# MoE round tail: the last expert's rows added with one multi-bank vector instruction per token block, with PSUM declared as one tensor, new semaphore counts and an earlier router token copy

A Trainium2 kernel in raw Bass, reviewed for correctness before it was run.

## The reference

~~~python
import math
import jax, jax.numpy as jnp
from jax import lax
import numpy as np
D_MODEL = 1024
BATCH = 1
SEQ = 256
DEPTH = 2
DEC_BATCH = 8
DEC_SEQ = 4
PAST_LEN = 1024
PAGE_SIZE = 128
HG_HEADS = 4
HG_DIM = 128
HG_WIDTH = HG_HEADS * HG_DIM
SSM_HEADS = 8
SSM_HEAD_DIM = 64
SSM_WIDTH = SSM_HEADS * SSM_HEAD_DIM
SSM_GROUPS = 2
SSM_STATE = 128
SSM_CONV = 4
SSM_CONV_DIM = SSM_WIDTH + 2 * SSM_GROUPS * SSM_STATE
ATT_WINDOWS = (128, 512, 2048)
ATT_DILATIONS = (1, 4, 16)
ATT_N_GROUPS = 3
ATT_HEADS = 4
ATT_HEAD_DIM = 64
ATT_WIDTH = ATT_HEADS * ATT_HEAD_DIM
ATT_KEYS = 128
ATT_BLOCK = 128
ATT_SCALE = ATT_HEAD_DIM ** -0.5
SCAN_CHUNK = 64
OFF_HG = 0
OFF_SSM = OFF_HG + 4 * HG_WIDTH
OFF_ATT = OFF_SSM + SSM_WIDTH + SSM_CONV_DIM + SSM_HEADS
OFF_GATE = OFF_ATT + ATT_N_GROUPS * 3 * ATT_WIDTH
N_IN = OFF_GATE + 3 * D_MODEL
D_FF = 11 * D_MODEL // 4
N_EXPERTS = 8
TOP_K = 2
D_FF_EXPERT = 7 * D_MODEL // 2
N_DENSE = (DEPTH + 1) // 2
N_MOE = DEPTH // 2
EPS = 1e-6
kernel_name = 'hybrid_hgrn2_ssd_dilated_decoder_step'
def rms_norm(x, gain):
    xf = x.astype(jnp.float32)
    y = xf * lax.rsqrt(jnp.mean(xf * xf, axis=-1, keepdims=True) + EPS)
    return (y * gain.astype(jnp.float32)).astype(x.dtype)
def _pad_time(a, pad):
    return jnp.pad(a, [(0, 0), (0, pad)] + [(0, 0)] * (a.ndim - 2))
def _to_chunks(a, c):
    b, l = a.shape[:2]
    return jnp.moveaxis(a.reshape((b, l // c, c) + a.shape[2:]), 1, 0)
def _from_chunks(a):
    n, b, c = a.shape[:3]
    return jnp.moveaxis(a, 0, 1).reshape((b, n * c) + a.shape[3:])
def hgrn2_recurrence(q, k, logf, v, s0):
    L = q.shape[1]
    c = min(SCAN_CHUNK, L)
    pad = (-L) % c
    qs, ks, fs, vs = [_to_chunks(_pad_time(a.astype(jnp.float32), pad), c) for a in (q, k, logf, v)]
    causal = jnp.tril(jnp.ones((c, c), dtype=bool))
    def step(S, inp):
        qc, kc, fc, vc = inp
        G = jnp.cumsum(fc, axis=1)
        rel = jnp.where(causal[None, :, :, None, None], G[:, :, None] - G[:, None, :], -jnp.inf)
        attn = jnp.einsum('bthd,bshd,btshd->bhts', qc, kc, jnp.exp(rel))
        o = (jnp.einsum('bhts,bshv->bthv', attn, vc)
             + jnp.einsum('bthd,bhdv->bthv', qc * jnp.exp(G), S))
        g_last = G[:, -1]
        k_dec = kc * jnp.exp(g_last[:, None] - G)
        S = jnp.exp(g_last)[..., None] * S + jnp.einsum('bshd,bshv->bhdv', k_dec, vc)
        return S, o
    S, o = lax.scan(step, s0.astype(jnp.float32), (qs, ks, fs, vs))
    return _from_chunks(o)[:, :L], S
def ssd_recurrence(x, dt, a, bm, cm, h0):
    b, L, H, P = x.shape
    G, N = bm.shape[2], bm.shape[3]
    R = H // G
    c = min(SCAN_CHUNK, L)
    pad = (-L) % c
    x = x.reshape(b, L, G, R, P)
    dt = dt.reshape(b, L, G, R)
    xs, dts, bs, cs = [_to_chunks(_pad_time(t.astype(jnp.float32), pad), c) for t in (x, dt, bm, cm)]
    la = a.astype(jnp.float32).reshape(G, R)
    causal = jnp.tril(jnp.ones((c, c), dtype=bool))
    def step(h, inp):
        xc, dtc, bc, cc = inp
        cum = jnp.cumsum(dtc * la, axis=1)
        rel = jnp.where(causal[None, :, :, None, None], cum[:, :, None] - cum[:, None, :], -jnp.inf)
        cb = jnp.einsum('btgn,bsgn->btsg', cc, bc)
        w = cb[..., None] * jnp.exp(rel) * dtc[:, None]
        y = jnp.einsum('btsgr,bsgrp->btgrp', w, xc)
        y = y + jnp.einsum('btgn,bgrpn->btgrp', cc, h) * jnp.exp(cum)[..., None]
        c_last = cum[:, -1]
        w_in = jnp.exp(c_last[:, None] - cum) * dtc
        h = jnp.exp(c_last)[..., None, None] * h + jnp.einsum('bsgrp,bsgn,bsgr->bgrpn', xc, bc, w_in)
        return h, y
    h, y = lax.scan(step, h0.astype(jnp.float32).reshape(b, G, R, P, N), (xs, dts, bs, cs))
    y = _from_chunks(y)[:, :L].reshape(b, L, H, P)
    return y, h.reshape(b, H, P, N)
def causal_dwconv(prefix, u, w, bias):
    L = u.shape[1]
    full = jnp.concatenate([prefix.astype(u.dtype), u], axis=1)
    y = bias
    for j in range(SSM_CONV):
        y = y + full[:, j:j + L] * w[j]
    return y, full[:, -(SSM_CONV - 1):]
def dilated_attention_prompt(q, k, v, dil):
    b, L, H, D = q.shape
    M = L // dil
    P = min(ATT_BLOCK, M)
    Mp = -(-M // P) * P
    nb = Mp // P
    def classes(a):
        return jnp.pad(a.reshape(b, M, dil, H, D), ((0, 0), (0, Mp - M), (0, 0), (0, 0), (0, 0)))
    def band(a):
        ap = jnp.pad(a, ((0, 0), (P, 0), (0, 0), (0, 0), (0, 0)))
        prev = ap[:, :Mp].reshape(b, nb, P, dil, H, D)
        cur = ap[:, P:].reshape(b, nb, P, dil, H, D)
        return jnp.concatenate([prev, cur], axis=2)
    qb = classes(q).reshape(b, nb, P, dil, H, D)
    kb = band(classes(k))
    vb = band(classes(v)).astype(jnp.float32)
    s = jnp.einsum('bnqrhd,bnkrhd->bnrhqk', qb, kb, preferred_element_type=jnp.float32) * ATT_SCALE
    iq = jnp.arange(P)[:, None]
    ik = jnp.arange(2 * P)[None, :]
    dist = P + iq - ik
    blk = jnp.arange(nb)[:, None, None]
    valid = (dist >= 0) & (dist <= ATT_KEYS) & (blk * P - P + ik >= 0)
    s = jnp.where(valid[None, :, None, None], s, -jnp.inf)
    m = jnp.max(s, axis=-1, keepdims=True)
    p = jnp.exp(s - m)
    den = jnp.sum(p, axis=-1, keepdims=True)
    o = jnp.einsum('bnrhqk,bnkrhd->bnqrhd', p, vb) / jnp.transpose(den, (0, 1, 4, 2, 3, 5))
    lse = jnp.transpose((m + jnp.log(den))[..., 0], (0, 1, 4, 2, 3))
    o = o.reshape(b, Mp, dil, H, D)[:, :M].reshape(b, L, H, D)
    lse = lse.reshape(b, Mp, dil, H)[:, :M].reshape(b, L, H)
    return o, lse
def dilated_attention_sample(q, k, v, buf, dil):
    wb, S = buf.shape[1], q.shape[1]
    keys = jnp.concatenate([buf[:, :, 0].astype(k.dtype), k], axis=1)
    vals = jnp.concatenate([buf[:, :, 1].astype(v.dtype), v], axis=1)
    idx = wb + jnp.arange(S)[:, None] - dil * jnp.arange(ATT_KEYS + 1)[None, :]
    valid = idx >= 0
    idx = jnp.maximum(idx, 0)
    kg = keys[:, idx]
    vg = vals[:, idx].astype(jnp.float32)
    s = jnp.einsum('bshd,bsjhd->bshj', q, kg, preferred_element_type=jnp.float32) * ATT_SCALE
    s = jnp.where(valid[None, :, None, :], s, -jnp.inf)
    m = jnp.max(s, axis=-1, keepdims=True)
    p = jnp.exp(s - m)
    den = jnp.sum(p, axis=-1, keepdims=True)
    o = jnp.einsum('bshj,bsjhd->bshd', p, vg) / den
    return o, (m + jnp.log(den))[..., 0]
def token_mixers(h, lb, w_in, hg_norm, conv_w, conv_b, dt_bias, a_log, d_skip, ssm_norm,
                 q_norm, k_norm, w_out_hg, w_out_ssm, w_out_att, w_o,
                 hg_s0, ssm_h0, conv_prefix, kv_bufs):
    b, L, _ = h.shape
    proj = h @ w_in
    hq, hf, hi, hg = jnp.split(proj[..., OFF_HG:OFF_SSM], 4, axis=-1)
    heads = lambda t: t.reshape(b, L, HG_HEADS, HG_DIM)
    fgate = lb + (1.0 - lb) * jax.nn.sigmoid(hf.astype(jnp.float32))
    o_hg, s_hg = hgrn2_recurrence(heads(jax.nn.silu(hq)), heads(1.0 - fgate),
                                  heads(jnp.log(fgate)), heads(hi), hg_s0)
    y_hg = (rms_norm(o_hg, hg_norm) * jax.nn.silu(heads(hg).astype(jnp.float32)))
    y_hg = y_hg.reshape(b, L, HG_WIDTH).astype(h.dtype)
    ssm = proj[..., OFF_SSM:OFF_ATT]
    z = ssm[..., :SSM_WIDTH]
    xbc = ssm[..., SSM_WIDTH:SSM_WIDTH + SSM_CONV_DIM]
    dt_raw = ssm[..., SSM_WIDTH + SSM_CONV_DIM:]
    xbc_c, conv_state = causal_dwconv(conv_prefix, xbc, conv_w, conv_b)
    xbc_c = jax.nn.silu(xbc_c)
    gn = SSM_GROUPS * SSM_STATE
    xs = xbc_c[..., :SSM_WIDTH].reshape(b, L, SSM_HEADS, SSM_HEAD_DIM)
    bm = xbc_c[..., SSM_WIDTH:SSM_WIDTH + gn].reshape(b, L, SSM_GROUPS, SSM_STATE)
    cm = xbc_c[..., SSM_WIDTH + gn:].reshape(b, L, SSM_GROUPS, SSM_STATE)
    dt = jax.nn.softplus(dt_raw.astype(jnp.float32) + dt_bias.astype(jnp.float32))
    a = -jnp.exp(a_log.astype(jnp.float32))
    y, s_ssm = ssd_recurrence(xs, dt, a, bm, cm, ssm_h0)
    y = y + d_skip.astype(jnp.float32)[:, None] * xs.astype(jnp.float32)
    y_ssm = rms_norm(y.reshape(b, L, SSM_WIDTH) * jax.nn.silu(z.astype(jnp.float32)), ssm_norm)
    y_ssm = y_ssm.astype(h.dtype)
    att = proj[..., OFF_ATT:OFF_GATE].reshape(b, L, ATT_N_GROUPS, 3, ATT_HEADS, ATT_HEAD_DIM)
    outs, lses, new_kv = [], [], []
    for g in range(ATT_N_GROUPS):
        qg = rms_norm(att[:, :, g, 0], q_norm[g])
        kg = rms_norm(att[:, :, g, 1], k_norm[g])
        vg = att[:, :, g, 2]
        if kv_bufs is None:
            o, lse = dilated_attention_prompt(qg, kg, vg, ATT_DILATIONS[g])
            keep = min(ATT_WINDOWS[g], L)
            new_kv.append(jnp.stack([kg, vg], axis=2)[:, L - keep:])
        else:
            o, lse = dilated_attention_sample(qg, kg, vg, kv_bufs[g], ATT_DILATIONS[g])
            new_kv.append(jnp.stack([kg, vg], axis=2))
        outs.append(o)
        lses.append(lse)
    wts = jax.nn.softmax(jnp.stack(lses), axis=0)
    y_att = jnp.sum(wts[..., None] * jnp.stack(outs), axis=0)
    y_att = y_att.reshape(b, L, ATT_WIDTH).astype(h.dtype)
    gates = jax.nn.sigmoid(proj[..., OFF_GATE:].astype(jnp.float32)).reshape(b, L, 3, D_MODEL)
    mixed = (gates[:, :, 0] * (y_hg @ w_out_hg)
             + gates[:, :, 1] * (y_ssm @ w_out_ssm)
             + gates[:, :, 2] * (y_att @ w_out_att))
    out = mixed.astype(h.dtype) @ w_o
    return out, (s_hg, s_ssm, conv_state, new_kv[0], new_kv[1], new_kv[2])
def swiglu(h, w_up, w_down):
    g, u = jnp.split(h @ w_up, 2, axis=-1)
    return (jax.nn.silu(g) * u) @ w_down
def moe_swiglu(h, w_router, w_up, w_down):
    logits = jnp.einsum('bld,de->ble', h, w_router, preferred_element_type=jnp.float32)
    top_v, top_i = lax.top_k(logits, TOP_K)
    top_w = jax.nn.softmax(top_v, axis=-1)
    combine = jnp.sum(top_w[..., None] * jax.nn.one_hot(top_i, N_EXPERTS, dtype=jnp.float32), axis=-2)
    out = jnp.zeros(h.shape, jnp.float32)
    for e in range(N_EXPERTS):
        out = out + combine[..., e:e + 1] * swiglu(h, w_up[e], w_down[e])
    return out.astype(h.dtype)
def setup_inputs(seed: int = 0) -> dict:
    key = jax.random.key(seed)
    ks = iter(jax.random.split(key, 40))
    f32 = jnp.float32
    nrm = lambda shape, scale: scale * jax.random.normal(next(ks), shape, f32)
    gain = lambda shape: 1.0 + 0.02 * jax.random.normal(next(ks), shape, f32)
    kv_shape = lambda w: (DEPTH, DEC_BATCH, min(w, PAST_LEN), 2, ATT_HEADS, ATT_HEAD_DIM)
    dt0 = jnp.exp(jax.random.uniform(next(ks), (DEPTH, SSM_HEADS), f32, math.log(1e-3), math.log(0.1)))
    dt_bias = dt0 + jnp.log(-jnp.expm1(-dt0))
    a_log = jnp.log(jax.random.uniform(next(ks), (DEPTH, SSM_HEADS), f32, 1.0, 16.0))
    return {
        'x_prompt': nrm((BATCH, SEQ, D_MODEL), 1.0),
        'x_sample': nrm((DEC_BATCH, DEC_SEQ, D_MODEL), 1.0),
        'state_hgrn': nrm((DEPTH, DEC_BATCH, HG_HEADS, HG_DIM, HG_DIM), 0.5),
        'state_ssm': nrm((DEPTH, DEC_BATCH, SSM_HEADS, SSM_HEAD_DIM, SSM_STATE), 0.3),
        'state_conv': nrm((DEPTH, DEC_BATCH, SSM_CONV - 1, SSM_CONV_DIM), 1.0),
        'cache_kv_w128': nrm(kv_shape(ATT_WINDOWS[0]), 1.0),
        'cache_kv_w512': nrm(kv_shape(ATT_WINDOWS[1]), 1.0),
        'cache_kv_w2048': nrm(kv_shape(ATT_WINDOWS[2]), 1.0),
        'w_in': nrm((DEPTH, D_MODEL, N_IN), D_MODEL ** -0.5),
        'mix_norm': gain((DEPTH, D_MODEL)),
        'hgrn_lb_logits': nrm((DEPTH, HG_WIDTH), 1.0),
        'hgrn_norm': gain((DEPTH, HG_DIM)),
        'ssm_conv_w': nrm((DEPTH, SSM_CONV, SSM_CONV_DIM), SSM_CONV ** -0.5),
        'ssm_conv_b': nrm((DEPTH, SSM_CONV_DIM), 0.02),
        'ssm_dt_bias': dt_bias,
        'ssm_a_log': a_log,
        'ssm_d': gain((DEPTH, SSM_HEADS)),
        'ssm_norm': gain((DEPTH, SSM_WIDTH)),
        'att_q_norm': gain((DEPTH, ATT_N_GROUPS, ATT_HEAD_DIM)),
        'att_k_norm': gain((DEPTH, ATT_N_GROUPS, ATT_HEAD_DIM)),
        'w_out_hgrn': nrm((DEPTH, HG_WIDTH, D_MODEL), HG_WIDTH ** -0.5),
        'w_out_ssm': nrm((DEPTH, SSM_WIDTH, D_MODEL), SSM_WIDTH ** -0.5),
        'w_out_att': nrm((DEPTH, ATT_WIDTH, D_MODEL), ATT_WIDTH ** -0.5),
        'w_o': nrm((DEPTH, D_MODEL, D_MODEL), D_MODEL ** -0.5),
        'ffn_norm': gain((DEPTH, D_MODEL)),
        'w_ffn_up': nrm((N_DENSE, D_MODEL, 2 * D_FF), D_MODEL ** -0.5),
        'w_ffn_down': nrm((N_DENSE, D_FF, D_MODEL), D_FF ** -0.5),
        'w_router': nrm((N_MOE, D_MODEL, N_EXPERTS), D_MODEL ** -0.5),
        'w_moe_up': nrm((N_MOE, N_EXPERTS, D_MODEL, 2 * D_FF_EXPERT), D_MODEL ** -0.5),
        'w_moe_down': nrm((N_MOE, N_EXPERTS, D_FF_EXPERT, D_MODEL), D_FF_EXPERT ** -0.5),
    }
def reference(x_prompt, x_sample, state_hgrn, state_ssm, state_conv, cache_kv_w128, cache_kv_w512,
              cache_kv_w2048, w_in, mix_norm, hgrn_lb_logits, hgrn_norm, ssm_conv_w, ssm_conv_b,
              ssm_dt_bias, ssm_a_log, ssm_d, ssm_norm, att_q_norm, att_k_norm, w_out_hgrn, w_out_ssm,
              w_out_att, w_o, ffn_norm, w_ffn_up, w_ffn_down, w_router, w_moe_up, w_moe_down):
    lb_soft = jax.nn.softmax(hgrn_lb_logits.astype(jnp.float32), axis=0)
    lb_table = jnp.cumsum(lb_soft, axis=0) - lb_soft[0]
    def run(x, layer_state):
        new_states = []
        for l in range(DEPTH):
            hg_s0, ssm_h0, conv_prefix, kv_bufs = layer_state(l, x.shape[0], x.dtype)
            h = rms_norm(x, mix_norm[l])
            mix_out, st = token_mixers(h, lb_table[l], w_in[l], hgrn_norm[l], ssm_conv_w[l], ssm_conv_b[l],
                                       ssm_dt_bias[l], ssm_a_log[l], ssm_d[l], ssm_norm[l],
                                       att_q_norm[l], att_k_norm[l], w_out_hgrn[l], w_out_ssm[l],
                                       w_out_att[l], w_o[l], hg_s0, ssm_h0, conv_prefix, kv_bufs)
            x = x + mix_out
            h = rms_norm(x, ffn_norm[l])
            if l % 2 == 0:
                x = x + swiglu(h, w_ffn_up[l // 2], w_ffn_down[l // 2])
            else:
                x = x + moe_swiglu(h, w_router[l // 2], w_moe_up[l // 2], w_moe_down[l // 2])
            new_states.append(st)
        return x, [jnp.stack(f) for f in zip(*new_states)]
    def fresh_state(l, b, dtype):
        return (jnp.zeros((b, HG_HEADS, HG_DIM, HG_DIM), jnp.float32),
                jnp.zeros((b, SSM_HEADS, SSM_HEAD_DIM, SSM_STATE), jnp.float32),
                jnp.zeros((b, SSM_CONV - 1, SSM_CONV_DIM), dtype),
                None)
    def cached_state(l, b, dtype):
        return (state_hgrn[l], state_ssm[l], state_conv[l],
                (cache_kv_w128[l], cache_kv_w512[l], cache_kv_w2048[l]))
    y_prompt, (p_hgrn, p_ssm, p_conv, p_kv128, p_kv512, p_kv2048) = run(x_prompt, fresh_state)
    y_sample, (s_hgrn, s_ssm, s_conv, s_kv128, s_kv512, s_kv2048) = run(x_sample, cached_state)
    return (y_prompt, y_sample, p_hgrn, p_ssm, p_conv, p_kv128, p_kv512, p_kv2048,
            s_hgrn, s_ssm, s_conv, s_kv128, s_kv512, s_kv2048)
_drawn_inputs = setup_inputs
def setup_inputs(seed=0):
    import zlib
    import numpy as np
    out = dict(_drawn_inputs(seed))
    spreads = {}
    factors = {'hgrn_norm': 2.814, 'ssm_d': 2.881, 'att_q_norm': 7.192, 'att_k_norm': 3.927}
    for name, (base, spread) in spreads.items():
        noise = np.random.default_rng([zlib.crc32(name.encode()), seed]).standard_normal(out[name].shape)
        drawn = base * np.exp(spread * noise) if base else spread * noise
        out[name] = __import__('jax').numpy.asarray(drawn.astype(out[name].dtype))
    for name, factor in factors.items():
        out[name] = (out[name] * factor).astype(out[name].dtype)
    return out
~~~

## The kernel before

This version passed the check below.

Parts that the change does not touch are left out, as marked.

~~~python
from contextlib import ExitStack
import concourse.bass as bass
from concourse import mybir
F32 = mybir.dt.float32
I32 = mybir.dt.int32
U32 = mybir.dt.uint32
ALU = mybir.AluOpType
ACT = mybir.ActivationFunctionType
AX = mybir.AxisListType
P = 128
D = 1024
KT = D // P
TP, DB, DS = 256, 8, 4
TS = DB * DS
T = TP + TS
DEPTH = 2
HH, SH, AH = 4, 8, 4
AG = 3
CONV = 4
TAIL = CONV - 1
NEXP = 8
FF = 11 * D // 4
FE = 7 * D // 2
NDT = FF // P
EPS = 1e-6
NEG = -1e30
LN_MIN = 1e-19
SCALE = 64 ** -0.5
OFF_SSM = 4 * HH * P
OFF_DT = OFF_SSM + 512 + 1024
OFF_ATT = OFF_DT + SH
N_IN = OFF_ATT + AG * 3 * 256 + 3 * D
BLK = [(0, 128), (128, 128), (256, 32)]
LEVELS = [1, 2, 4, 8, 16, 32, 64, 128]
PADW = TAIL + TP
PADT = PADW + DB * (TAIL + DS)
CW = PADT - TAIL
SLAB = 2048
RING = 4
ESLAB = 4608
MRING = 7
CAP = 96
OFF_END = 8192.0
TT = CAP // 32
FA, FB = 512, 384
V_MIX, V_FFN, V_CW, V_CB, V_SN, V_HN, V_LB, V_QN, V_KN, V_N = 0, 8, 16, 48, 56, 60, 61, 65, 68, 71
NS_HG, NS_SSM, NS_AG, NS_OUT, NS_WO = 8, 6, 21, 5, 4
N_PROJ = 2 * (NS_HG + NS_SSM + NS_AG)
AT_VTOK, AT_LEVEL, AT_SAME, AT_DT, AT_KD, AT_CTAIL, AT_HG_ST, AT_TOKC = 14, 19, 20, 27, 35, 36, 37, 39
AT_HEAD, AT_QK, AT_HG_MEAN = (38, 40, 43, 45), (42, 49, 62), 47
AT_XTOK, AT_BTOK, AT_EVENT, AT_SSM_ST, AT_STATE, AT_SSM_MEAN, AT_KV = 50, 51, 52, 54, (55, 58, 61, 64), 67, 69
QK_BANKS = ((4, 0, 2, 1), (0, 1, 2, 4), (0, 1, 2, 3))
GATE0 = 46
NKEY = 128 + 4 * 128 + 4 * 64 + AG * TS
NS_MIX = NS_HG + NS_SSM + NS_AG + NS_OUT + NS_WO
NS_DUP, NS_DDN = NDT, 2 * KT
NS_DENSE = NS_DUP + NS_DDN
SIG_MAX = 2.0 ** 62
PER = dict(
# ... lines 60 to 71 left out
FFN_PER = dict(f_gained=8, f_squared=8, f_summed=1, f_rstd=1, f_ready=8)
def hybrid_decoder(nc, x_prompt, x_sample, state_hgrn, state_ssm, state_conv, cache_kv_w128, cache_kv_w512,
# ... lines 74 to 77 left out
                   s_hgrn, s_ssm, s_conv, s_kv128, s_kv512, s_kv2048):
    ctx = ExitStack()
    with ctx:
        def sb(name, shape, dt=F32):
            return ctx.enter_context(nc.sbuf_tensor(name, shape, dt))
        def sem(name):
            return ctx.enter_context(nc.semaphore(name))
# ... lines 85 to 113 left out
        G = view(arena, A0, 4, T)
# ... lines 115 to 176 left out
        first_pick = view(arena, 5376, TT, CAP)
        xrow = [xT[:, :, :].rearrange("p k t -> p (k t)")[:, D * b:D * b + D] for b in range(2)]
        xrow.append(view(arena, 5888, D))
        ylo = [eslot[0][:, 0:D], eslot[0][:, D:2 * D], eslot[1][:, 0:D]]
        yhi = [eslot[0][:, 2 * D:3 * D], eslot[0][:, 3 * D:4 * D], eslot[1][:, D:2 * D]]
# ... lines 182 to 194 left out
        two = lambda i: view(arena, 10236 + 6 * i, 3, 2)
        order2, first_slot, rank2, near, place, weight2, masked = (two(i) for i in range(7))
        slot_row = two(7).bitcast(I32)
        hi_7, hi_at = arena[:, 10284:10287], arena[:, 10287:10290]
# ... lines 199 to 210 left out
        PT = [[arena[:, 17664:18048], arena[:, 18048:18432]], [arena[:, 18432:18816], over[:, 4736:5120]]]
# ... lines 212 to 220 left out
        own_row = sb("own_row", [P, 2, 4 * DS])
        amask = sb("amask", [P, 2, 3 * P])
        smask = sb("smask", [P, P])
        rmask = sb("rmask", [P, DS])
        nmask = sb("nmask", [P, AG * TS])
        hmask = sb("hmask", [P, 2 * AH])
        tmask = sb("tmask", [P, 2 * DS])
        reset = sb("reset", [P, T])
        iota = sb("iota", [P, P])
        steps = sb("steps", [P, 5 * T])
        dts = steps[0:SH, :].rearrange("p (i t) -> p i t", i=5)
        cum_below = steps[32:32 + SH, 2 * T:3 * T]
        hg = [view(arena, 2688, TT, KT, 32), view(steps, 0, TT, KT, 32)]
        last_cols = [view(arena, 10368, T), view(arena, 10368 + T, T), view(steps, KT * CAP, T)]
        kb_far = [v[:, 5:7, :] for v in whole] + [view(steps, 0, 2, 256), view(over, 1280, 2, 256)]
        vecs = sb("vecs", [P, DEPTH, V_N])
        lb = sb("lb", [P, DEPTH, 2, 4])
        hv = sb("hv", [SH, DEPTH, 3])
        wdt = sb("wdt", [P, KT, SH])
        dskip = sb("dskip", [P, DEPTH, 4])
        ep = sb("ep", [P, 4, TS])
        col = sb("col", [P, 40])
        eps = sb("eps", [P, 1])
        lbe = sb("lbe", [P, DEPTH, 4])
        bank = [ctx.enter_context(nc.psum_tensor(f"bank{i}", [P, 512], F32)) for i in range(8)]
        signals = {name: sem(name) for name in PER | FFN_PER}
        raised = dict.fromkeys(PER | FFN_PER, 0)
        def at(name, L, k=1):
            return signals[name], L * PER[name] + k
        def at_norm(name, L, which, k=1):
            if which == 0:
                return at(name, L, k)
            return signals[FFN_NAME[name]], k
        def norm_signal(name, which):
            return FFN_NAME[name] if which else name
        FFN_NAME = dict(x_gained="f_gained", x_squared="f_squared", x_summed="f_summed", rstd_ready="f_rstd", h_ready="f_ready")
        def up(name):
            raised[name] += 1
            return signals[name], 1
        bank_filled = [sem(f"bank_filled{i}") for i in range(8)]
        bank_drained = [sem(f"bank_drained{i}") for i in range(8)]
        slab_in = [sem(f"slab_in{i}") for i in range(RING)]
        st_out = sem("st_out")
        ident_ready, consts_ready, vecs_in, x_in = map(sem, ("ident_ready", "consts_ready", "vecs_in", "x_in"))
        lb_ready, wdt_in, cstate_in, stored = map(sem, ("lb_ready", "wdt_in", "cstate_in", "stored"))
        s0_in = [sem(f"s0_in{i}") for i in range(2)]
        h0_in = [sem(f"h0_in{i}") for i in range(2)]
        conv_out, kv_out = [0] * DEPTH, [0] * DEPTH
        up_exp, a_ready, lb_exp = map(
# ... lines 270 to 428 left out
        for b in range(3):
            for k in range(2):
                job(("xrow", b, k), ((5, 6), (7, 3), (0, 1))[b][k])
        def filled(key):
            b, n = jobs[key]
# ... lines 434 to 439 left out
        KEY_BUFFER = [0, 1, 2, 0, 1, 2, 0, 1]
        VALUE_BUFFER = [6, 2, 0, 1, 3, 4, 7, 5]
# ... lines 442 to 488 left out
        xslots = nc.dram_tensor("xslots", (NEXP * CAP, D), F32).ap()
        yslots = nc.dram_tensor("yslots", (NEXP * CAP, D), F32).ap()
# ... lines 491 to 496 left out
        LOOP = dict(m_slab=21, m_exp=2 * TT, m_gated=2 * TT, m_hid=2 * TT, m_hidT=2 * TT, m_y=2)
        loop_signals = {name: sem(name) for name in LOOP}
        loop_raised = dict.fromkeys(LOOP, 0)
        (w_router_in, rounds_ready, dve_loop, top_apart, top_exp, chosen_ready, router_x, router_sq, token_rstd) = map(
            sem, ("w_router_in", "rounds_ready", "dve_loop", "top_apart", "top_exp", "chosen_ready", "router_x",
                  "router_sq", "token_rstd"))
        (x_seeded, tok_half0, tok_half1, slots_ready, x_scattered, x_here, y_out, y_added, out_stored,
         wait_passed) = map(
            sem, ("x_seeded", "tok_half0", "tok_half1", "slots_ready", "x_scattered", "x_here", "y_out", "y_added",
                  "out_stored", "wait_passed"))
        router_summed = sem("router_summed")
        tok_scaled, picked, gathered, first_here, row_turned, last_picked, last_turned, last_copied, last_rows = map(
            sem, ("tok_scaled", "picked", "gathered", "first_here", "row_turned", "last_picked", "last_turned",
                  "last_copied", "last_rows"))
        rows_back = sem("rows_back")
        NDVE = 11
# ... lines 513 to 519 left out
        def advance(eng, *names):
            for name in names:
                eng.sem_inc(loop_signals[name], LOOP[name])
        eslabs = []
        for part in ("A", "B"):
# ... lines 525 to 529 left out
        PERSLOT = len(eslabs) // MRING
# ... lines 531 to 543 left out
        def _(sp):
# ... lines 545 to 562 left out
            def load_cache(L, which, b):
# ... lines 564 to 569 left out
                for e in range(2):
                    sp.dma_start(kb_far[i][64 * e:64 * e + 64], c2048[:, e:4:2, which, :]).then_inc(k_in[i], 16)
            for b, (t0, n) in enumerate(BLK):
                src = x_prompt[0, t0:t0 + n, :] if t0 < TP else x_sample.rearrange("b i d -> (b i) d")
                sp.dma_start(arena[0:n, b * D:(b + 1) * D], src).then_inc(x_in, 16)
# ... lines 575 to 666 left out
            sp.dma_start(wr, w_router[0].rearrange("(k p) e -> p k e", p=P)).then_inc(w_router_in, 16)
            weights_until(len(slabs))
            up_v = w_moe_up[0].rearrange("e (k p) n -> p e k n", p=P)
            down_v = w_moe_down[0].rearrange("e (k p) n -> p e k n", p=P)
            end = sp.alloc_register("sp_rounds")
            with sp.Fori(0, end) as r:
                for e in range(NEXP):
                    it = expert(r, e)
                    for n, (kind, k0, nk) in enumerate(eslabs):
                        if n >= MRING:
                            sp.wait_ge(*eslab_used(it, n - MRING))
                        else:
                            sp.wait_ge(*eslab_used(it - 1, n - MRING + len(eslabs)))
                        if kind == "d":
                            src = down_v[:, e, k0:k0 + nk, :]
                        else:
                            w = 4 * (FA if kind[1] == "A" else FB)
                            col0 = (FE if kind[0] == "u" else 0) + (0 if kind[1] == "A" else 4 * FA)
                            src = up_v[:, e, k0:k0 + nk, col0:col0 + w]
                        sp.dma_start(eslab_view(n), src).then_inc(slab_here[n % MRING], 16)
                    if e == 1:
                        load_rounds(sp, end)
                for b, (t0, n) in enumerate(BLK):
                    dst = y_prompt[0, t0:t0 + n, :] if t0 < TP else y_sample.rearrange("b i d -> (b i) d")
                    sp.wait_ge(y_added, 18 * r + 10 + 4 * b)
                    sp.dma_start(dst, xrow[b][0:n, :]).then_inc(out_stored, 16)
            sp.wait_ge(stored, 16 * stores[0])
            sp.wait_ge(st_out, 16 * 2 * DEPTH)
            for i in range(2):
                sp.wait_ge(s0_in[i], 16 * 4 * DEPTH)
                sp.wait_ge(h0_in[i], 16 * 4 * DEPTH)
        @block.gpsimd
        def _(pool):
            count = [0]
            def step(ins):
                count[0] += 1
                ins.then_inc(pool_order, 1)
                pool.wait_ge(pool_order, count[0])
            def say(ins, name, L, k=1):
                ins.then_inc(*up(name))
                pool.wait_ge(*at(name, L, k))
            gp = nc.gpsimd
            step(gp.memset(ident[:, :], 0.0))
            gp.affine_select(out=ident[:, :], in_=ident[:, :], compare_op=ALU.not_equal, fill=1.0, base=0,
                             pattern=[[-1, P]], channel_multiplier=1).then_inc(ident_ready, 1)
            pool.wait_ge(ident_ready, 1)
            step(gp.memset(ones[:, :], 1.0))
            step(gp.memset(eps[:, :], EPS))
            step(gp.memset(pairs[:, :], 0.0))
# ... lines 716 to 821 left out
            with pool.Fori(0, end) as r:
                pool.wait_ge(slots_ready, r + 1)
                pool.wait_ge(tok_scaled, 3 * r + 3)
                pool.sem_inc(wait_passed, 1)
                for b, (t0, n) in enumerate(BLK):
                    for k in range(2):
                        put_rows(xslots, slot_row[0:n, b, k:k + 1], htok[0:n, b, :]).then_inc(x_scattered, 16)
# ... lines 829 to 831 left out
                pool.wait_ge(*lat("m_slab", last, 16))
                pool.sem_inc(wait_passed, 1)
                for b, (t0, n) in enumerate(BLK):
                    get_rows(ylo[b][0:n, :], slot_row[0:n, b, 0:1], yslots).then_inc(rows_back, 16)
                    get_rows(yhi[b][0:n, :], slot_early[0:n, b:b + 1], yslots).then_inc(rows_back, 16)
        @block.tensor
        def _(pe):
# ... lines 839 to 841 left out
            def open_bank(key):
# ... lines 843 to 845 left out
                if n > 0:
                    pe.wait_ge(bank_drained[b], n)
                return bank[b]
            def close_bank(ins, key):
                ins.then_inc(bank_filled[jobs[key][0]], 1)
# ... lines 851 to 1046 left out
            def ssd_b_rows(L):
                for b in range(2):
                    yield from token_rows(("btok", L, b), xs, b, (4, 5))
                for g in range(2):
                    acc = open_bank(("cb", L, g))
                    B, C = xs[:, 4 + g, :], xs[:, 6 + g, :]
# ... lines 1053 to 1348 left out
            def mixer(L):
# ... lines 1350 to 1418 left out
                for s in range(NS_WO):
                    w = take_slab(KT, 256)
                    for i in range(2):
# ... lines 1422 to 1428 left out
                        if L == DEPTH - 1 and s == 0 and i == 0:
                            pe.sem_inc(loop_signals["m_slab"], 2)
                        m = 2 * s + i
                        if L == DEPTH - 1 and m > 0:
# ... lines 1433 to 1436 left out
            def router_tile(m):
# ... lines 1438 to 1441 left out
                pe.wait_ge(router_x, m + 1)
                for b, (t0, n) in enumerate(BLK):
                    ins = put(acc[0:n, 8 * b:8 * b + 8], hT[:, m, t0:t0 + n], wr[:, m, :], m == 0 and b == 0,
                              m == KT - 1 and b == 2)
                if m == KT - 1:
                    close_bank(ins, ("logits", 0))
                for b, (t0, n) in enumerate(BLK):
                    key = ("htok", b, m // 4)
                    rows = open_bank(key) if m % 4 == 0 else psum(key)
# ... lines 1451 to 1483 left out
            pe.wait_ge(x_in, 48)
            for b, (t0, n) in enumerate(BLK):
                for k in range(2):
                    acc = open_bank(("xin", b, k))
# ... lines 1488 to 1500 left out
            def turn_rows(b):
                t0, n = BLK[b]
                for k in range(2):
                    acc = open_bank(("xrow", b, k))
                    for i in range(4):
                        ins = turn(acc[0:n, P * i:P * i + P], xT[:, 4 * k + i, t0:t0 + n])
                    close_bank(ins, ("xrow", b, k))
            sums = open_bank(("sums", 0))
            pe.wait_ge(router_summed, KT - 1)
            for b, (t0, n) in enumerate(BLK):
                ins = put(sums[0:n, b:b + 1], xsq[:, 0, t0:t0 + n], ones[:, 0:1], b == 0, b == 2)
            close_bank(ins, ("sums", 0))
            pe.wait_ge(*drained(("wo", 1, KT - 1)))
            pe.sem_inc(loop_signals["m_slab"], LOOP["m_slab"] - 18)
            turn_rows(0)
            turn_rows(1)
            acc = open_bank(("rank", 0))
            pe.wait_ge(chosen_ready, 1)
            for b, (t0, n) in enumerate(BLK):
                for c in range(b + 1):
                    rows = P if c < b else n
                    to = ones[0:P, 0:n] if c < b else causal[0:n, 0:n]
                    put(acc[0:n, 8 * b:8 * b + 8], to, chosen[0:rows, c, :], b == 0, False)
            for b, (t0, n) in enumerate(BLK):
                ins = put(acc[0:1, 32:32 + NEXP], ones[0:n, 0:1], chosen[0:n, b, :], False, b == 2)
            close_bank(ins, ("rank", 0))
# ... lines 1527 to 1532 left out
            with pe.Fori(0, end) as r:
# ... lines 1534 to 1536 left out
                for k in range(KT):
                    for b, (t0, n) in enumerate(BLK):
                        for q in range(4):
                            ins = put(bank[first_bank[k // 4]][32 * q:32 * q + 32, CAP * (k % 4):CAP * (k % 4) + CAP],
                                      htokv[0:n, b, q, 32 * k:32 * k + 32], first_pick[0:n, b, :], b == 0, b == 2)
                    if k % 4 == 3:
                        ins.then_inc(gathered, 1)
                for b in range(3):
                    for k in range(2):
                        pe.wait_ge(*drained(("xrow", b, k)))
                for e in range(NEXP):
                    it = expert(r, e)
                    def turn_last(b):
                        for tb, (t0, nt) in enumerate(BLK):
                            ins = turn(bank[y_bank[b % 2]][:, t0:t0 + nt], last_pick[0:nt, tb, b, :])
                        ins.then_inc(last_turned, 1)
                    def slab_product(n, out):
# ... lines 1554 to 1557 left out
                        for i in range(nk):
                            k = k0 + i
                            strips = w[:, i, :].rearrange("p (j q c) -> p q j c", q=4, c=32)
                            for b in range(TT):
                                for q in range(4):
                                    acc = bank[out[b]][32 * q:32 * q + 32, 0:f].rearrange("t (j c) -> t j c", c=32)
                                    ins = put(acc, hg[e % 2][:, b, k, :], strips[:, q], k == 0, k == KT - 1)
                        ins.then_inc(*lup("m_slab"))
                    def slab_down(n):
# ... lines 1567 to 1569 left out
                        for i in range(4):
                            t = 4 * c + i
                            for b in range(TT):
                                for o in range(4):
                                    ins = put(bank[y_bank[b // 2]][32 * o:32 * o + 32, 256 * (b % 2):256 * (b % 2) + 256],
                                              hidT[:, b, t, :], w[:, i, 256 * o:256 * o + 256],
                                              t == 0 and b % 2 == 0, t == 27)
# ... lines 1577 to 1588 left out
                            pe.wait_ge(*lat("m_y", it - 1, 2))
                            pe.wait_ge(last_picked, 3 * r + 3)
                            turn_last(0)
                            turn_last(1)
                        if e == NEXP - 1 and n == 7:
                            pe.wait_ge(last_copied, 3 * r + 1)
                            turn_last(2)
                    pe.wait_ge(*lat("m_gated", it, TT))
                    for n in range(8, 11):
                        slab_product(n, gate_bank)
                    pe.wait_ge(*lat("m_hid", it, TT))
                    for n in range(11, 14):
                        slab_product(n, up_bank)
                    if e == NEXP - 1:
                        pe.wait_ge(last_copied, 3 * r + 3)
                    pe.wait_ge(*lat("m_y", it - 1, 2))
                    pe.wait_ge(*lat("m_hidT", it, TT))
                    for n in range(14, 21):
                        slab_down(n)
                        if n == 17:
                            pe.wait_ge(*lat("m_hidT", it, 2 * TT))
                    if e == 0:
                        load_rounds(pe, end)
                for tb, (t0, nt) in enumerate(BLK):
                    if tb == 2:
                        pe.wait_ge(y_added, 18 * r + 10)
                        pe.sem_inc(wait_passed, 1)
                    for b in range(TT):
                        if tb == 0 and b != 1:
                            pe.wait_ge(*lat("m_y", expert(r, NEXP - 1), 1 + b // 2))
                        for o in range(4):
                            rows = slice(32 * o, 32 * o + 32)
                            acc = bank[(o, 4 + o, o)[tb]][0:nt, 256 * (tb // 2):256 * (tb // 2) + 256]
                            ins = put(acc, last_cols[b][rows, t0:t0 + nt], yb[rows, b, :], b == 0, b == TT - 1)
                    ins.then_inc(last_rows, 1)
        @block.scalar
        def _(act):
            count = [0]
            def step(ins):
                count[0] += 1
                ins.then_inc(act_order, 1)
                act.wait_ge(act_order, count[0])
            def say(ins, name, L, k=1):
                ins.then_inc(*up(name))
                act.wait_ge(*at(name, L, k))
            def say_norm(ins, name, L, which, k=1):
                ins.then_inc(*up(norm_signal(name, which)))
                act.wait_ge(*at_norm(name, L, which, k))
            def empty(ins, key):
                ins.then_inc(bank_drained[jobs[key][0]], 1)
                act.wait_ge(*drained(key))
            def fn(out, in_, f, **kw):
                return nc.scalar.activation(out, in_, f, **kw)
            def copy_out(out, key, src):
                act.wait_ge(*filled(key))
                empty(fn(out, src, ACT.Copy), key)
            def halve_out(out, key, src):
                act.wait_ge(*filled(key))
                empty(fn(out, src, ACT.Copy, scale=0.5), key)
            def features_mean(L, which):
# ... lines 1649 to 1745 left out
            def attention(L):
                act.wait_ge(*at("ssm_done", L))
                for g in range(AG):
                    for b, (t0, n) in enumerate(BLK):
                        key = ("kvtok", L, g, b)
                        copy_out(kvtok[0:n, b, g, :], key, psum(key)[0:n, :])
# ... lines 1752 to 1913 left out
            for L in range(DEPTH):
# ... lines 1915 to 1927 left out
                for k, src in enumerate((ssm_dt_bias, ssm_a_log, ssm_d)):
                    act.dma_start(hv[:, L, k:k + 1], src[L].rearrange("(h a) -> h a", a=1)).then_inc(vecs_in, 16)
            for b, (t0, n) in enumerate(BLK):
                for k in range(2):
                    key = ("xin", b, k)
# ... lines 1933 to 1936 left out
                key = ("vecs", L)
                act.wait_ge(*filled(key))
                step(fn(vecs[:, L, 0:V_CW], psum(key)[:, 0:V_CW], ACT.Copy))
                step(fn(vecs[:, L, V_CW:V_SN], psum(key)[:, V_CW:V_SN], ACT.Copy, scale=0.5))
                empty(fn(vecs[:, L, V_SN:V_N], psum(key)[:, V_SN:V_N], ACT.Copy), key)
            for L in range(DEPTH):
                mixer(L)
                if L == 0:
                    dense(L)
            def token_copies(half):
                for b, (t0, n) in enumerate(BLK):
                    key = ("htok", b, half)
                    act.wait_ge(*filled(key))
                    out = htokv[0:n, b, :, P * half:P * half + P].rearrange("t g (k f) -> t k g f", k=4)
                    src = psum(key)[0:n, :].rearrange("t (k g f) -> t k g f", k=4, g=4)
                    ins = fn(out, src, ACT.Copy)
                    ins.then_inc((tok_half0, tok_half1)[half], 1)
                    act.wait_ge((tok_half0, tok_half1)[half], b + 1)
                    act.sem_inc(bank_drained[jobs[key][0]], 1)
            for m in range(KT):
                act.wait_ge(*drained(("wo", 1, m)))
                ins = fn(xsq[:, m, :], xT[:, m, :], ACT.Square)
                ins.then_inc(router_sq, 1)
                act.wait_ge(router_sq, m + 1)
                if m == 5:
                    token_copies(0)
            step(fn(t_ln[:, 0:1], eps[:, :], ACT.Ln))
            key = ("sums", 0)
            act.wait_ge(*filled(key))
            step(fn(t_ln[:, 0:2], psum(key)[:, 0:2], ACT.Ln, scale=1.0 / D, bias=eps[:, :]))
            empty(fn(t_ln[0:TS, 2:3], psum(key)[0:TS, 2:3], ACT.Ln, scale=1.0 / D, bias=eps[0:TS, :]), key)
            ins = fn(t_rstd, t_ln, ACT.Exp, scale=-0.5)
            ins.then_inc(token_rstd, 1)
            token_copies(1)
            act.wait_ge(token_rstd, 1)
            act.wait_ge(top_apart, 1)
            ins = fn(rw[:, 0, :], rw[:, 0, :], ACT.Exp)
            ins.then_inc(top_exp, 1)
            act.wait_ge(top_exp, 1)
            act.wait_ge(*filled(("xrow", 2, 1)))
            for b, (t0, n) in enumerate(BLK):
                for k in range(2):
                    key = ("xrow", b, k)
                    copy_out(xrow[b][0:n, 512 * k:512 * k + 512], key, psum(key)[0:n, :])
            advance(act, "m_exp", "m_y")
            end = act.alloc_register("act_rounds")
            def load_rows(e):
                for q, src in enumerate(slots_of(xslots, e)):
                    act.dma_start(hraw[32 * q:32 * q + 32, :].rearrange("p (b c) -> p b c", b=TT), src).then_inc(x_here, 16)
# ... lines 1986 to 1988 left out
            with act.Fori(0, end) as r:
                for i in range(2):
                    act.wait_ge(gathered, 2 * r + i + 1)
                    fn(hg[0][:, :, 4 * i:4 * i + 4, :].rearrange("p f k t -> p k f t"),
                       bank[(2, 4)[i]][:, 0:4 * CAP].rearrange("p (k f t) -> p k f t", k=4, f=TT), ACT.Copy
                       ).then_inc(first_here, 1)
                for b, (t0, n) in enumerate(BLK):
                    fn(htok[0:n, b, :], htok[0:n, b, :], ACT.Copy, scale=pick_scale[0:n, b:b + 1]).then_inc(tok_scaled, 1)
                act.wait_ge(tok_scaled, 3 * r + 3)
                act.sem_inc(wait_passed, 1)
                act.wait_ge(x_scattered, 96 * (r + 1))
                load_rows(1)
                for e in range(NEXP):
                    it = expert(r, e)
                    def gate_exp(part):
# ... lines 2004 to 2006 left out
                        for b in range(TT):
                            fn(ex[:, b, :], bank[b][:, 0:f], ACT.Tanh, scale=0.5).then_inc(*lup("m_exp"))
                    if 0 < e < NEXP - 1:
                        act.wait_ge(row_turned, 7 * r + e)
                        load_rows(e + 1)
                    gate_exp("A")
                    if e == NEXP - 1:
                        for b in range(TT):
                            act.wait_ge(last_turned, 3 * r + b + 1)
                            fn(last_cols[b], bank[6 + b % 2][:, 0:T], ACT.Copy).then_inc(last_copied, 1)
                    gate_exp("B")
                    if e == 0:
                        load_rounds(act, end)
                    act.wait_ge(*lat("m_slab", it, done_after["d"]))
                    yf = yb.rearrange("p b n -> p (b n)")
                    fn(yf[:, 0:512], bank[6][:, :], ACT.Copy).then_inc(*lup("m_y"))
                    fn(yf[:, 512:768], bank[7][:, 0:256], ACT.Copy).then_inc(*lup("m_y"))
                    if e < NEXP - 1:
                        act.wait_ge(*lat("m_y", it, 2))
# ... lines 2026 to 2028 left out
        def _(dve):
# ... lines 2030 to 2337 left out
            def sample_rows(L):
                near, far = ("sS", L, 0), ("sS", L, 1)
                dve.wait_ge(*filled(far))
                def by_residue(v):
                    return v.rearrange("p (r k) -> p r k", r=4)
                def masked(at0, key, c0, n, mask, residues):
                    out, src = kv_rows[:, at0:at0 + n], psum(key)[:, c0:c0 + n]
                    if residues:
# ... lines 2346 to 2583 left out
            empty(ve.tensor_copy(lg[0:TS, 2, :], psum(key)[0:TS, 16:24]), key)
            for b, (t0, n) in enumerate(BLK):
                step(ve.max(top[0:n, b, :], lg[0:n, b, :]))
                step(ve.max_index(topi[0:n, b, :], top[0:n, b, :], lg[0:n, b, :]))
# ... lines 2588 to 2617 left out
            def pick_first(step):
                step(tt(rank_0, rank2[:, :, 0], lo_0, ALU.mult))
                for b, (t0, n) in enumerate(BLK):
                    ve.tensor_scalar(first_pick[0:n, b, :].rearrange("p (f t) -> p f t", f=TT),
                                     iota[0:n, 1:CAP + 1].rearrange("p (t f) -> p f t", f=TT), rank_0[0:n, b:b + 1],
# ... lines 2623 to 2649 left out
            for b in range(3):
                dve.wait_ge(*drained(("xrow", b, 1)))
            advance(dve, "m_gated", "m_hid", "m_hidT")
            end = dve.alloc_register("dve_rounds")
            def add_expert(b, rows, weight):
                n = BLK[b][1]
                ve.scalar_tensor_tensor(xrow[b][0:n, :], rows[b][0:n, :], weight, xrow[b][0:n, :],
                                        ALU.mult, ALU.add).then_inc(y_added, 1)
            with dve.Fori(0, end) as r:
                order = [0]
# ... lines 2660 to 2663 left out
                def turn_expert(e):
                    dve.wait_ge(x_here, 64 * (7 * r + e))
                    ve.transpose(hg[e % 2].rearrange("p b k t -> p (b k t)"), hraw).then_inc(row_turned, 1)
                lstep(tt(masked, weight2, near, ALU.mult))
                lstep(ve.scalar_tensor_tensor(early2, hi_7, 0.0, masked[:, :, 1], ALU.is_equal, ALU.mult))
                for e in range(NEXP):
                    it = expert(r, e)
                    def gate(part):
                        ex, f, k0 = (exA, FA, 0) if part == "A" else (exB, FB, TT)
                        for b in range(TT):
                            x = ex[:, b, :]
                            dve.wait_ge(*lat("m_exp", it, k0 + b + 1))
                            sigmoid_times(x, x, bank[b][:, 0:f]).then_inc(*lup("m_gated"))
                    def hidden(part):
                        ex, f, k0 = (exA, FA, 0) if part == "A" else (exB, FB, TT)
                        dve.wait_ge(*lat("m_gated", it, k0 + TT))
                        dve.wait_ge(*lat("m_slab", it, done_after["u" + part]))
                        for b in range(TT):
                            halved(ex[:, b, :], ex[:, b, :], bank[3 + b][:, 0:f], ALU.mult).then_inc(*lup("m_hid"))
                        t0 = 0 if part == "A" else 4 * FA // P
                        for b in range(TT):
                            dve.wait_ge(*lat("m_hid", it, k0 + b + 1))
                            ve.transpose(hidT[:, b, t0:t0 + f // 32, :].rearrange("p j t -> p (j t)"), ex[:, b, :]
                                         ).then_inc(*lup("m_hidT"))
                    gate("A")
                    if e < NEXP - 1:
                        turn_expert(e + 1)
                    else:
                        for b, (t0, n) in enumerate(BLK):
                            slots = iota[0:n, 1:CAP + 1].rearrange("p (t f) -> p f t", f=TT)
                            ve.tensor_scalar(last_pick[0:n, b, :, :].rearrange("p f (q t) -> p f q t", q=4),
                                             slots.unsqueeze(2).to_broadcast([n, TT, 4, 32]), rank_7[0:n, b:b + 1], None,
                                             ALU.is_equal).then_inc(last_picked, 1)
                    hidden("A")
                    gate("B")
                    hidden("B")
                    if e == 0:
                        load_rounds(dve, end)
                dve.wait_ge(rows_back, 96 * (r + 1))
                for b in range(3):
                    add_expert(b, ylo, masked[0:BLK[b][1], b, 0:1])
                for b in range(3):
                    dve.wait_ge(y_added, 18 * r + b + 1)
                    add_expert(b, yhi, early2[0:BLK[b][1], b:b + 1])
                dve.wait_ge(y_added, 18 * r + 6)
                for b, (t0, n) in enumerate(BLK):
                    dve.wait_ge(last_rows, 3 * r + b + 1)
                    for o in range(4):
                        x = xrow[b][0:n, 256 * o:256 * o + 256]
                        y = bank[(o, 4 + o, o)[b]][0:n, 256 * (b // 2):256 * (b // 2) + 256]
                        ve.scalar_tensor_tensor(x, y, masked[0:n, b, 1:2], x, ALU.mult, ALU.add).then_inc(y_added, 1)
                dve.wait_ge(tok_scaled, 3 * r + 3)
                lstep(ve.memset(pick_scale, 1.0))
                lstep(ve.tensor_scalar(rank2, rank2, float(-CAP), None, ALU.add))
                pick_first(lstep)
                to_slots(lstep, r + 2)
                dve.wait_ge(out_stored, 48 * (r + 1))
                assert order[0] == NDVE, order
        assert raised == {k: DEPTH * v for k, v in PER.items()} | FFN_PER, raised
        assert loop_raised == {k: NEXP * v for k, v in LOOP.items()}, loop_raised
_INS = ['x_prompt', 'x_sample', 'state_hgrn', 'state_ssm', 'state_conv', 'cache_kv_w128', 'cache_kv_w512',
        'cache_kv_w2048', 'w_in', 'mix_norm', 'hgrn_lb_logits', 'hgrn_norm', 'ssm_conv_w', 'ssm_conv_b',
        'ssm_dt_bias', 'ssm_a_log', 'ssm_d', 'ssm_norm', 'att_q_norm', 'att_k_norm', 'w_out_hgrn', 'w_out_ssm',
        'w_out_att', 'w_o', 'ffn_norm', 'w_ffn_up', 'w_ffn_down', 'w_router', 'w_moe_up', 'w_moe_down']
_OUTS = [(1, 256, 1024), (8, 4, 1024), (2, 1, 4, 128, 128), (2, 1, 8, 64, 128), (2, 1, 3, 1024),
         (2, 1, 128, 2, 4, 64), (2, 1, 256, 2, 4, 64), (2, 1, 256, 2, 4, 64),
         (2, 8, 4, 128, 128), (2, 8, 8, 64, 128), (2, 8, 3, 1024),
         (2, 8, 4, 2, 4, 64), (2, 8, 4, 2, 4, 64), (2, 8, 4, 2, 4, 64)]
def kernel(**inputs):
    import numpy as _np
    import concourse.bacc as _bacc
    from concourse import mybir as _mybir
    from concourse.bass_utils import run_bass_kernel_spmd as _run
    nc = _bacc.Bacc("TRN2", target_bir_lowering=False, num_devices=1)
    arrays, args = {}, []
    for name in _INS:
        a = _np.ascontiguousarray(inputs[name])
        arrays[f"in_{name}_dram"] = a
        args.append(nc.dram_tensor(f"in_{name}_dram", a.shape, _mybir.dt.from_np(a.dtype), kind="ExternalInput").ap())
    for i, shape in enumerate(_OUTS):
        args.append(nc.dram_tensor(f"out_{i}_dram", shape, _mybir.dt.float32, kind="ExternalOutput").ap())
# ... lines 2745 to 2748 left out
~~~

## The change

All eight PSUM banks become one tensor, so that a single VectorE instruction can read the last expert's rows for a token block out of four banks at once. That replaces twelve adds per round by three. The preparation of the next round's slots moves ahead of these adds, so VectorE does it while TensorE is still busy, and TensorE now waits for the adds once, at the end of the round. ScalarE also copies the first half of the router's token rows one step sooner.

~~~diff
--- before.py
+++ after.py
@@ -241,9 +241,10 @@
         ep = sb("ep", [P, 4, TS])
         col = sb("col", [P, 40])
         eps = sb("eps", [P, 1])
         lbe = sb("lbe", [P, DEPTH, 4])
-        bank = [ctx.enter_context(nc.psum_tensor(f"bank{i}", [P, 512], F32)) for i in range(8)]
+        banks = ctx.enter_context(nc.psum_tensor("bank", [P, 8, 512], F32))
+        bank = [banks[:, i, :] for i in range(8)]
         signals = {name: sem(name) for name in PER | FFN_PER}
         raised = dict.fromkeys(PER | FFN_PER, 0)
         def at(name, L, k=1):
             return signals[name], L * PER[name] + k
@@ -687,9 +688,9 @@
                     if e == 1:
                         load_rounds(sp, end)
                 for b, (t0, n) in enumerate(BLK):
                     dst = y_prompt[0, t0:t0 + n, :] if t0 < TP else y_sample.rearrange("b i d -> (b i) d")
-                    sp.wait_ge(y_added, 18 * r + 10 + 4 * b)
+                    sp.wait_ge(y_added, 9 * r + 7 + b)
                     sp.dma_start(dst, xrow[b][0:n, :]).then_inc(out_stored, 16)
             sp.wait_ge(stored, 16 * stores[0])
             sp.wait_ge(st_out, 16 * 2 * DEPTH)
             for i in range(2):
@@ -1609,19 +1610,18 @@
                             pe.wait_ge(*lat("m_hidT", it, 2 * TT))
                     if e == 0:
                         load_rounds(pe, end)
                 for tb, (t0, nt) in enumerate(BLK):
-                    if tb == 2:
-                        pe.wait_ge(y_added, 18 * r + 10)
-                        pe.sem_inc(wait_passed, 1)
                     for b in range(TT):
                         if tb == 0 and b != 1:
                             pe.wait_ge(*lat("m_y", expert(r, NEXP - 1), 1 + b // 2))
                         for o in range(4):
                             rows = slice(32 * o, 32 * o + 32)
                             acc = bank[(o, 4 + o, o)[tb]][0:nt, 256 * (tb // 2):256 * (tb // 2) + 256]
                             ins = put(acc, last_cols[b][rows, t0:t0 + nt], yb[rows, b, :], b == 0, b == TT - 1)
                     ins.then_inc(last_rows, 1)
+                pe.wait_ge(y_added, 9 * r + 9)
+                pe.sem_inc(wait_passed, 1)
         @block.scalar
         def _(act):
             count = [0]
             def step(ins):
@@ -1957,9 +1957,9 @@
                 act.wait_ge(*drained(("wo", 1, m)))
                 ins = fn(xsq[:, m, :], xT[:, m, :], ACT.Square)
                 ins.then_inc(router_sq, 1)
                 act.wait_ge(router_sq, m + 1)
-                if m == 5:
+                if m == 4:
                     token_copies(0)
             step(fn(t_ln[:, 0:1], eps[:, :], ACT.Ln))
             key = ("sums", 0)
             act.wait_ge(*filled(key))
@@ -2702,22 +2702,21 @@
                 dve.wait_ge(rows_back, 96 * (r + 1))
                 for b in range(3):
                     add_expert(b, ylo, masked[0:BLK[b][1], b, 0:1])
                 for b in range(3):
-                    dve.wait_ge(y_added, 18 * r + b + 1)
+                    dve.wait_ge(y_added, 9 * r + b + 1)
                     add_expert(b, yhi, early2[0:BLK[b][1], b:b + 1])
-                dve.wait_ge(y_added, 18 * r + 6)
-                for b, (t0, n) in enumerate(BLK):
-                    dve.wait_ge(last_rows, 3 * r + b + 1)
-                    for o in range(4):
-                        x = xrow[b][0:n, 256 * o:256 * o + 256]
-                        y = bank[(o, 4 + o, o)[b]][0:n, 256 * (b // 2):256 * (b // 2) + 256]
-                        ve.scalar_tensor_tensor(x, y, masked[0:n, b, 1:2], x, ALU.mult, ALU.add).then_inc(y_added, 1)
+                dve.wait_ge(y_added, 9 * r + 6)
                 dve.wait_ge(tok_scaled, 3 * r + 3)
                 lstep(ve.memset(pick_scale, 1.0))
                 lstep(ve.tensor_scalar(rank2, rank2, float(-CAP), None, ALU.add))
                 pick_first(lstep)
                 to_slots(lstep, r + 2)
+                for b, (t0, n) in enumerate(BLK):
+                    dve.wait_ge(last_rows, 3 * r + b + 1)
+                    x = xrow[b][0:n, :].rearrange("t (o c) -> t o c", o=4)
+                    y = banks[0:n, (0, 4, 0)[b]:(4, 8, 4)[b], 256 * (b // 2):256 * (b // 2) + 256]
+                    ve.scalar_tensor_tensor(x, y, masked[0:n, b, 1:2], x, ALU.mult, ALU.add).then_inc(y_added, 1)
                 dve.wait_ge(out_stored, 48 * (r + 1))
                 assert order[0] == NDVE, order
         assert raised == {k: DEPTH * v for k, v in PER.items()} | FFN_PER, raised
         assert loop_raised == {k: NEXP * v for k, v in LOOP.items()}, loop_raised
~~~

## The check

The check is the build for the chip, then a run in the instruction-level simulator with its race detector on. The run must end, and the outputs must be finite and agree with the reference within bounds. The ways it can end:

A. it passes
B. a data race: two accesses to the same memory (SBUF, PSUM or DRAM) that nothing orders, a PSUM bank conflict among them
C. a semaphore race: a wait that different increments can meet, or an increment or clear that is not ordered with a wait and can change what the wait sees
D. deadlock or hang: instructions wait on each other for ever, whether the build finds the cycle, the simulator stops, or the run times out
E. NaN or inf turns up in an output or on the way
F. wrong values: finite, but they differ from the reference by more than the check allows
G. a read of memory that was never written or still holds another tile's data, or an access out of bounds
H. the build refuses the kernel: no space, an operand or instruction that the hardware rules do not allow, or a check of the builder such as low-precision accumulation
I. the chip stops the program with an error

## The review, before the run

**`y_added` counts.** Each round now gives 3 (`ylo`) + 3 (`yhi`) + 3 (last rows) = 9.
- SyncE waits for `9 * r + 7 + b`, VectorE for `9 * r + b + 1` and `9 * r + 6`, and TensorE for `9 * r + 9`. All match, and only VectorE raises the semaphore.
- No cycle shows. The adds need `last_rows`, which TensorE raises before its wait at the end of the round. No visible code waits for `wait_passed`.

**Reordered slot work.**
- `first_pick` and `pick_scale` are rewritten after `dve.wait_ge(tok_scaled, 3 * r + 3)`, so the gather and the scaling that read them are over.
- `slot_row` is rewritten after `rows_back` reaches `96 * (r + 1)`, so the indirect loads have read it.
- `masked[..., 1]` is now read after `to_slots`. That is safe unless the hidden body uses `masked` as scratch; its one visible write is at the top of the round.
- `slots_ready` now rises before the adds. Pool is still held by the next round's `tok_scaled`. TensorE's next gather into banks 2 and 4 is held by `9 * r + 9`.
- The next round's weight loads over `ylo`/`yhi` follow SyncE's three `y_added` waits.
- The next write of `masked` follows `out_stored`, which itself needs the adds.

**Shapes.** `x` is `[n, 4, 256]`, and `y` is `banks[0:n, 0:4 or 4:8, 256 columns]`, also `[n, 4, 256]`. There is one PSUM input, and reading several banks in one VectorE instruction is allowed. Eight banks of 512 fp32 fill the 16 KiB partition exactly. Each `bank[i]` is still one whole bank, so matmul outputs stay inside a bank.

**`m == 4`.** The first-half token rows close at router tile 3. The visible condition `m > 0` suggests that tile is issued after `wo` tile 4. ScalarE may stall there, but nothing visible that TensorE or VectorE needs first comes from ScalarE's step 5. Aliasing of `htok` is hidden, which leaves a small risk.

**The least trusted place: banks 0–3 between blocks 0 and 2.** TensorE writes to `bank[(o, 4 + o, o)[tb]]`:
- tb 0: banks 0–3, columns 0:256, partitions 0–127.
- tb 1: banks 4–7, columns 0:256.
- tb 2: banks 0–3 again, columns 256:512, partitions 0–31.

VectorE's add for block 0 reads banks 0–3, columns 0:256, all 128 partitions. It starts once `last_rows` reaches `3 * r + 1`.

The old code held tb 2 with `pe.wait_ge(y_added, 18 * r + 10)`, where 10 = 6 + the four adds of block 0. The new wait for `9 * r + 9` stands after the whole `tb` loop. TensorE therefore goes from tb 1 into tb 2 with nothing telling it that VectorE has left banks 0–3.

VectorE orders its read only after tb 0, not before or after tb 2. Moving the adds later in VectorE's program only makes the read later; it gives no order.

The columns are disjoint, but the Trainium skill's PSUM page says that a collision is per bank and 32-partition quadrant, whatever the columns. Quadrant 0 of banks 0–3 is shared here. In addition, tb 2's first matmul (`b == 0`) clears the written-bits over that whole bank and quadrant. The data survive, so the values need not change.

In time, tb 1's twelve matmuls may outlast the one 1024-element read, and then no overlap would occur. A detector that goes by actual overlap could let this pass. One that goes by semaphore order reports TensorE's write against VectorE's read in the same bank.

**Numerics.** The order of additions per element is unchanged: `ylo`, `yhi`, last expert.

Chances: A 0.20, B 0.67, C 0.03, D 0.03, E 0.01, F 0.02, G 0.01, H 0.02, I 0.01.
Forecast: B

## The result

The version failed with a data race.

~~~text
PsumBankConflict: PSUM bank conflict (core 0): DVE READ(bank) and the earlier PE WRITE(bank) both use PSUM bank 0, partitions 0-31, and nothing orders them: the earlier instruction is PE instruction #10021 and engine DVE is only synchronized with PE instructions through #10000. Two engines may not access one 2048-byte PSUM bank within the same 32-partition quadrant at the same time, reads included and whether or not their bytes overlap (here partitions 0-31 on PE and 0-127 on DVE): the bank is one single-ported RAM per partition and the hardware does not arbitrate. On trn2 the NEFF runs to completion and NRT reports TRAINIUM_NC_ERROR_TYPE_PSUM_COLLISION (NRT_EXEC_COMPLETED_WITH_ERR, code 1004), a colliding read can return corrupted data and a colliding Activation or DVE write is mostly dropped; measured for every pairing of a PE write, an Activation read or write and a DVE read or write in one block, clean across quadrants and across banks. Order the two with a semaphore wait, or put them on different banks. (neuron-cc's scheduler fences such pairs, in a pass concourse does not run; Tile serializes the accesses to each PSUM bank.)
Prior Instruction I-13597 :  PE Matmult out=[dt.float32@bank_set+256:[[4096, 32], [1, 256]]] in=[dt.float32@hflat_set+2048:[[2304, 32], [1, 256]], dt.float32@steps_set+1024:[[1440, 32], [1, 32]]] start_tensor_calc=False stop_tensor_calc=True tile_size=(32, 32) tile_position=(0, 0) 
Current Instruction I-18894 : DVE TensorScalarPtr wait:S[last_rows]>=R[DVE_tmp_18891] out=[dt.float32@xT_set:[[2304, 128], [1, 1024]]] in=[dt.float32@bank_set:[[4096, 128], [512, 4], [1, 256]], dt.float32@mem_set+10273:[[43392, 128], [1, 1]], dt.float32@xT_set:[[2304, 128], [1, 1024]]] op0=AluOpType.mult reverse0=False op1=AluOpType.add reverse1=False apply_transpose=False is_tensor_scalar_addr=False is_scalar_tensor_tensor=True is_tensor_tensor_scan=False negate_second_output=False  update:S[y_added]++1
~~~

## The repair

A later version passed the same check. Against the failing version:

~~~diff
--- before.py
+++ after.py
@@ -1605,18 +1605,21 @@
                     pe.wait_ge(*lat("m_y", it - 1, 2))
                     pe.wait_ge(*lat("m_hidT", it, TT))
                     for n in range(14, 21):
                         slab_down(n)
                         if n == 17:
                             pe.wait_ge(*lat("m_hidT", it, 2 * TT))
                     if e == 0:
                         load_rounds(pe, end)
                 for tb, (t0, nt) in enumerate(BLK):
+                    if tb == 2:
+                        pe.wait_ge(y_added, 9 * r + 7)
+                        pe.sem_inc(wait_passed, 1)
                     for b in range(TT):
                         if tb == 0 and b != 1:
                             pe.wait_ge(*lat("m_y", expert(r, NEXP - 1), 1 + b // 2))
                         for o in range(4):
                             rows = slice(32 * o, 32 * o + 32)
                             acc = bank[(o, 4 + o, o)[tb]][0:nt, 256 * (tb // 2):256 * (tb // 2) + 256]
                             ins = put(acc, last_cols[b][rows, t0:t0 + nt], yb[rows, b, :], b == 0, b == TT - 1)
                     ins.then_inc(last_rows, 1)
                 pe.wait_ge(y_added, 9 * r + 9)
~~~

## Why

**The fault.** The change removed `pe.wait_ge(y_added, 18 * r + 10)` from before block 2 of TensorE's last loop. It put `pe.wait_ge(y_added, 9 * r + 9)` after the whole loop instead.

The loop writes to `bank[(o, 4 + o, o)[tb]]`. Block 0 fills banks 0–3, columns 0:256. Block 1 fills banks 4–7. Block 2 returns to banks 0–3, columns 256:512, on 32 partitions. VectorE's add for block 0 reads `banks[0:n, 0:4, 0:256]` on 128 partitions, after only `dve.wait_ge(last_rows, 3 * r + b + 1)` with `b = 0`. Bank 0, partitions 0–31, is therefore used by both engines. The columns differ, but the rule is per bank and quadrant.

**The message, counted out.**
- The current instruction is `DVE TensorScalarPtr`. It reads `bank_set:[[4096, 128], [512, 4], [1, 256]]`, which is four banks from bank 0, column 0. It writes to `xT_set`, where `xrow[0]` lies, so it is the add for block 0.
- The prior instruction writes to `bank_set+256` on 32 partitions, which is bank 0, columns 256:512, so `tb = 2` and `o = 0`. Its operand `steps_set+1024` is `last_cols[2]`, which starts at `KT * CAP = 768`, plus `t0 = 256`. Hence `b = 2`, which agrees with `stop_tensor_calc=True`.
- Each block issues 3 × 4 = 12 matmuls. Take the last matmul of block 0, which raises `last_rows` to `3 * r + 1`, as #10000. Block 1 is then #10001–#10012. Block 2 starts at #10013, and its `b = 2`, `o = 0` matmul is #10013 + 8 = #10021. These are the two numbers in the message: VectorE knows TensorE through the end of block 0 and no further.

The write is called earlier, so by the time of VectorE's read TensorE had already issued this block 2 matmul. The same change put `pick_first` and `to_slots` before the adds, which makes the read later. That may explain this order in time, but it does not make the race; the lost wait does. Whether the two accesses really overlapped in time is not shown.

**The repair.** Before block 2 it adds `pe.wait_ge(y_added, 9 * r + 7)`. The value is right for the new count: three `ylo` adds, three `yhi` adds and the add for block 0 make 7 of the round's 9. VectorE raises the semaphore as that add completes, so its read of banks 0–3 is over before TensorE writes there again. This restores the order the old wait gave; it does not merely silence the check.

It makes no cycle. In TensorE's order the raise of `last_rows` at the end of block 0 comes before the new wait. Of this loop's increments, the add for block 0 waits only for that raise, so it does not wait for block 2. Block 1 uses banks 4–7, which block 2 does not touch. The wait at `9 * r + 9` stays, and holds TensorE's next round until all three adds are done.

The added `pe.sem_inc(wait_passed, 1)` orders nothing here that can be seen. No wait on `wait_passed` is among the printed lines, so its purpose is not settled.

**Not the cause.** The single tensor `banks` only changes names and lets one instruction read four banks; each `bank[i]` is still one bank. Four separate adds without the wait would have had no order either (not run). The new `9 * r` counts and `m == 4` are untouched by the repair, and the repaired version passes with them.

## On a chip

Yes, when the two accesses overlap in time. The Trainium skill's PSUM page reports that a TensorE write and a VectorE read in one bank and quadrant, disjoint columns included, raise a collision error, that the run still goes to its end and returns status 1004, and that the colliding read mostly returns wrong data, here sums that go into the output rows. No chip run of this kernel is shown, so how often the overlap would occur is open.

## The review in hindsight

The review forecast the right letter and named the place. The step that decided it was following the bank index `(o, 4 + o, o)[tb]` through all three blocks, then asking what the removed wait had protected: "nothing telling it that VectorE has left banks 0–3" is the fault in the message, which reports quadrant 0 of bank 0, one of those banks. It also did not let disjoint columns pass as safe.

One estimate leaned the wrong way. "In time, tb 1's twelve matmuls may outlast the one 1024-element read" assumes that VectorE starts its read as soon as block 0 is finished. The code does not guarantee that: `lstep(ve.memset(pick_scale, 1.0))`, `pick_first(lstep)` and `to_slots(lstep, r + 2)` now stand before the adds, and `rows_back` must arrive first. The message has TensorE's block 2 write first and VectorE's read after it. The review had itself said that the move makes the read later, but did not carry this into the estimate.

The checks of the `9 * r` counts hold: those lines stay in the version that passed.

## What to carry to other kernels

When a wait is moved or merged, list every buffer it protected and find the first reuse of each after its old place; a wait at the end of a loop does not protect a bank that the loop itself comes back to. Treat PSUM as shared per bank and 32-partition quadrant: different columns do not separate two engines. Moving the reader later in its own program gives no order by itself, so check that a semaphore, directly or through other engines, leads from the reader's completion to the next writer, or that the two use different banks or different quadrants.
